# A change to a kernel

A Trainium2 kernel in raw Bass. Each change is traced through the code before it is run; then its result is given, and at the end why.

## The inputs

From the reference program:

~~~python
D_MODEL = 1024
BATCH = 1
SEQ = 1024
DEPTH = 1
DEC_BATCH = 8
DEC_SEQ = 8
PAST_LEN = 8192
PAGE_SIZE = 128
EPS = 1e-6
CONV_W = 4
LRU_WIDTH = D_MODEL
LRU_BLOCKS = 16
LRU_BLOCK = LRU_WIDTH // LRU_BLOCKS
LRU_C = 8.0
GLA_HEADS = 4
GLA_DK = D_MODEL // (2 * GLA_HEADS)
GLA_DV = D_MODEL // GLA_HEADS
GLA_RANK = 16
GLA_TAU = 16.0
GLA_CHUNK = 64
SSD_HEADS = 16
SSD_HEADDIM = D_MODEL // SSD_HEADS
SSD_WIDTH = SSD_HEADS * SSD_HEADDIM
SSD_GROUPS = 2
SSD_STATE = 64
SSD_CHUNK = 64
SSD_CONV_CH = SSD_WIDTH + 2 * SSD_GROUPS * SSD_STATE
MEM_TOKENS = 256
XA_HEADS = 4
XA_HD = D_MODEL // XA_HEADS
D_FF = 256 * (-(-(8 * D_MODEL) // (3 * 256)))
N_BRANCH = 3
IN_SIZES = (LRU_WIDTH, LRU_WIDTH,
            GLA_HEADS * GLA_DK, GLA_HEADS * GLA_DK, GLA_HEADS * GLA_DV, GLA_HEADS * GLA_DV, GLA_RANK,
            SSD_WIDTH, SSD_CONV_CH, SSD_HEADS,
            N_BRANCH * D_MODEL)
N_IN = sum(IN_SIZES)
kernel_name = 'hybrid_lru_gla_ssd_decoder_step'
~~~

The reference program's inputs, by name, type and shape:

~~~text
x_prompt: float32 [1, 1024, 1024]
x_sample: float32 [8, 8, 1024]
mem_prompt: float32 [1, 256, 1024]
state_lru_h: float32 [1, 8, 1024]
state_lru_conv: float32 [1, 8, 3, 1024]
state_gla_S: float32 [1, 8, 4, 128, 256]
state_ssd_h: float32 [1, 8, 16, 64, 64]
state_ssd_conv: float32 [1, 8, 3, 1280]
cache_mem_k: float32 [1, 8, 256, 4, 256]
cache_mem_v: float32 [1, 8, 256, 4, 256]
norm_mix: float32 [1, 1024]
w_in: float32 [1, 1024, 10528]
lru_conv_w: float32 [1, 4, 1024]
lru_conv_b: float32 [1, 1024]
lru_wa: float32 [1, 16, 64, 64]
lru_ba: float32 [1, 1024]
lru_wx: float32 [1, 16, 64, 64]
lru_bx: float32 [1, 1024]
lru_lambda: float32 [1, 1024]
w_lru_out: float32 [1, 1024, 1024]
gla_w_alpha: float32 [1, 16, 512]
gla_b_alpha: float32 [1, 512]
gla_norm: float32 [1, 256]
w_gla_out: float32 [1, 1024, 1024]
ssd_conv_w: float32 [1, 4, 1280]
ssd_conv_b: float32 [1, 1280]
ssd_dt_bias: float32 [1, 16]
ssd_a_log: float32 [1, 16]
ssd_d: float32 [1, 16]
ssd_norm: float32 [1, 1024]
w_ssd_out: float32 [1, 1024, 1024]
w_mix_out: float32 [1, 1024, 1024]
norm_xattn: float32 [1, 1024]
norm_mem: float32 [1, 1024]
w_xq: float32 [1, 1024, 1024]
w_xk: float32 [1, 1024, 1024]
w_xv: float32 [1, 1024, 1024]
w_xo: float32 [1, 1024, 1024]
norm_ffn: float32 [1, 1024]
w_ffn_gate: float32 [1, 1024, 2816]
w_ffn_up: float32 [1, 1024, 2816]
w_ffn_down: float32 [1, 2816, 1024]
norm_final: float32 [1024]
~~~

## The kernel

This version passes the check below. Parts that the changes do not touch are left out, as marked.

~~~python
from contextlib import ExitStack
import concourse.bass as bass
from concourse import mybir
F32 = mybir.dt.float32
F32R = mybir.dt.float32r
ALU = mybir.AluOpType
ACT = mybir.ActivationFunctionType
AX_X = mybir.AxisListType.X
P = 128
D = 1024
DT = D // P
LP = 1024
NB = 8
LS = 8
TS = NB * LS
T = LP + TS
TT = LP // P
GROUPS = [(0, 384), (384, 384), (768, 320)]
# ... lines 19 to 22 left out
SH, HD, NS = 16, 64, 64
# ... lines 24 to 26 left out
XH, XD = 4, 256
PAIRS = NB // 2
MEM_JOBS = [(kind, t) for kind in ("mk", "mv") for t in range(DT)]
MEM_BEHIND = [f"ob2_{t}" for t in range(2, DT - 1)] + [f"mx{t}" for t in range(DT)] + [f"xq{t}" for t in range(1, 4)]
MEM_JOB = dict(zip(MEM_BEHIND, MEM_JOBS))
# ... lines 32 to 48 left out
R_NMIX, R_NX, R_NFFN, R_NFIN, R_NMEM, R_NSSD, R_GLA, NROW = 40, 41, 42, 43, 44, 45, 46, 47
# ... lines 50 to 53 left out
    at = 0
# ... lines 55 to 70 left out
                      + [((_h, TT, p), 16 - 2 * _end // NB) for p in range(NB // 2)] + [((_h, TT, NB), _end)])
OWN_BANK = {}
for _h in range(GH):
# ... lines 74 to 80 stand in the diff
OWN_BANK |= {"pk0": 4, "pk1": 5, "lx0:0": 4, "lg0:0": 5}
# ... lines 82 to 88 stand in the diff
                  + [(("s", _b), 0 if _b in (2, 5) else 12) for _b in range(NB)]
                  + [(("s", NB), 24), (("s", NB + 1), 24)])
LAST = {(g, 2 + 2 * i): 3 * (g - 1) + i for g in (1, 2) for i in range(3)}
OWN_BANK |= {f"fd{FC - 1}_{_t}:{_g}": (_g * DT + _t + 4) % 6 for _t in range(DT) for _g in range(len(GROUPS))}
OWN_BANK |= {f"yt{_c}:{_a}": 2 * (_c % 3) + _a for _c in range(TT + 1) for _a in range(2)}
def plan():
    w, jobs = [], []
    def memory(behind):
        if behind in MEM_JOB:
            kind, t = MEM_JOB[behind]
            use([("x" + kind[1], t * P)], f"{kind}{t}", n=1)
    def gap(key):
        for name, t, g, first, end in GAPS[key]:
            if first == 0:
                jobs.append(f"{name}:{g}")
            if first == 0 and g == 0:
                w.append(("in", C_GATE + int(name[2]) * D + t * P, f"{name}:2"))
    def banks(name, n=len(GROUPS)):
        jobs.extend(f"{name}:{g}" for g in range(n))
    def use(tiles, *names, n=len(GROUPS)):
        for name in names:
            banks(name, n)
        if len(tiles) == 2 and len(w) % SLOTS == SLOTS - 1:
            tiles = tiles[::-1]
        w.extend((*tile, f"{names[-1]}:{n - 1}") for tile in tiles)
    for c in range(TT + 1):
        if c == 2:
            jobs.extend(["pk0", "pk1"])
        banks(f"xt{c}", 2)
    def out_jobs(b, name):
        for t in range(DT):
# ... lines 120 to 122 left out
            if b == 2:
                if t == 0:
                    banks("mt0", 2)
                    banks("mt1", 2)
# ... lines 127 to 129 left out
    jobs[-6:] = [f"{name}:{g}" for g in range(3) for name in ("lx0", "lg0")]
    for t in range(DT):
# ... lines 132 to 135 left out
        banks(f"lr{t}")
        banks(f"li{t}")
# ... lines 138 to 140 left out
    banks("lt", 2)
    out_jobs(0, "lru_out")
    for h in range(GH):
        banks(f"ga{h}")
# ... lines 145 to 149 left out
        banks(f"gt{h}")
        jobs.extend([f"go{h}_0:1", f"go{h}_0:2"])
        for c in range(TT):
            gap((h, c))
            if c + 1 < TT:
                jobs.append(f"go{h}_{c + 1}:2")
            jobs.extend([f"go{h}_{c}:0", f"go{h}_{c + 1}:1"])
        for p in range(NB // 2):
            gap((h, TT, p))
            if p == 0:
                jobs.extend([f"go{h}_{TT}:2", f"go{h}_{TT}:0"])
# ... lines 161 to 163 left out
    jobs.append("dtt")
    for t in range(CT):
        use([("in", C_XBC + t * P)], f"sx{t}")
        if t:
            banks(f"st{t - 1}")
    for t in range(DT):
        use([("in", C_Z + t * P)], f"sz{t}")
# ... lines 171 to 185 stand in the diff
        gap(("s", b))
    for i in range(2):
        gap(("s", NB + i))
    out_jobs(2, "ssd_out")
    for t in range(DT):
        use([("mix", t * P)], f"mx{t}")
        if t == DT - 1:
            banks("vt0", 2)
        memory(f"mx{t}")
        if t in (1, 3):
            banks(f"kt{t // 2}", 2)
    for t in range(DT):
        use([("xq", t * P)], f"xq{t}")
        memory(f"xq{t}")
        if t == 4:
            banks("vt1", 2)
    banks("xs0", 2)
    banks("sk0", 4)
    banks("xs1", 2)
    for c in range(TT):
        banks(f"xp{c}", 2)
        if 1 <= c < PAIRS:
            banks(f"sk{2 * c}", 4)
        if 1 <= c < TT - 1:
            banks(f"xs{c + 1}", 2)
        if 1 <= c <= PAIRS:
            banks(f"sp{c - 1}", 1)
        if c < PAIRS:
            banks(f"sk{2 * c + 1}", 4)
        if 1 <= c < PAIRS:
            banks(f"so{c - 1}", 1)
        if c == PAIRS + 1:
            banks(f"sw{PAIRS - 1}", 1)
        if c in XO_IN:
            jobs.append("xo{}:{}".format(*XO_IN[c]))
        banks(f"xv{c}", 2)
        if 1 <= c < PAIRS:
            banks(f"sw{c - 1}", 1)
        elif c == PAIRS:
            banks(f"so{PAIRS - 1}", 1)
    jobs.append("xo{}:{}".format(*XO_IN[TT]))
    w.extend(("xo", t * P, f"xo{t}:2") for t in XO_ORDER)
    jobs.extend(f"xo{t}:2" for t in XO_ORDER[:2])
    for t in XO_ORDER[2:]:
        banks(f"xo{t}")
# ... lines 231 to 236 left out
    w.extend((("fd", (FC - 1, i), f"fd{FC - 1}_{4 * i + 3}:2") for i in range(2)))
# ... lines 238 to 254 left out
STEP = {name: n + 1 for n, name in enumerate(("eps", "sc", "nb", "dt_raw", "dt_done", "h_zero", "dab", "cz"))}
# ... lines 256 to 260 left out
def build(nc, ins, outs):
    I, O = ins, outs
    ctx = ExitStack()
    with ctx:
        def sb(name, shape, dt=F32):
            return ctx.enter_context(nc.sbuf_tensor(name, shape, dt))
        def sem(name):
            return ctx.enter_context(nc.semaphore(name))
# ... lines 269 to 273 left out
        def at(name, shape, dt, offset):
            return nc.alloc_sbuf_tensor_at(name, shape, dt, offset=base + offset)
        HALF = 4 * DT * T
# ... lines 277 to 290 left out
        XT = at("XT", [P, 2, TT + 1, P], F32, 3 * HALF)
        KM = at("KM", [P, 2, D], F32, 3 * HALF + 8 * (TT + 1) * P)
        MNh = at("MNh", [P, DT, M], F32R, 4 * HALF - 8 * DT * M)
        MNl = at("MNl", [P, DT, M], F32R, 4 * HALF - 4 * DT * M)
        MAh = at("MAh", [P, DT, M], F32R, 4 * (DT - 2) * T)
        MAl = at("MAl", [P, DT, M], F32R, HALF + 4 * (DT - 2) * T)
        Q = at("Q", [P, DT, T], F32, 3 * HALF)
        Fh = at("Fh", [P, 2, 2, T], F32R, 3 * HALF)
        Fl = at("Fl", [P, 2, 2, T], F32R, 3 * HALF + 16 * T)
        Wh = at("Wh", [P, SLOTS, DT, P], F32R, 4 * HALF + 4 * SLOTS * DT * P)
        Wr = at("Wr", [P, SLOTS, DT, P], F32, 4 * HALF)
        Wl = at("Wl", [P, SLOTS, DT, P], F32R, 4 * HALF)
        WK = sb("WK", [P, 8 * WT])
        ident = sb("ident", [P, P])
        ones = sb("ones", [P, P])
        m_le = sb("m_le", [P, P])
        m_gt = sb("m_gt", [P, P])
        m_ch = sb("m_ch", [P, P])
        s_le = sb("s_le", [TS, TS])
        s_gt = sb("s_gt", [TS, TS])
# ... lines 311 to 314 left out
        PV = sb("PV", [P, DT, NROW])
        SMALL = 4 * HALF + 8 * SLOTS * DT * P
# ... lines 317 to 322 left out
        LAM = sb("LAM", [P, 4, DT])
        EPSC = sb("EPSC", [P, 1])
        ST = sb("ST", [P, 48])
        def wk(i, n=WT, off=0):
            return WK[:, i * WT + off:i * WT + off + n]
        PS = ctx.enter_context(nc.psum_tensor("PS", [P, RING, 512], F32))
        PM = ctx.enter_context(nc.psum_tensor("PM", [P, 2, 512], F32))
        DTK = wk(7, 288).rearrange("p (s c h) -> p s c h", s=2, c=TT + 1)
        H_ssd = wk(7, 512, 288)
        CBM = wk(7, 256, 800)
        DBC = wk(7, SH, 1056)
        DTB, ALOG = wk(7, SH, 1072), wk(7, SH, 1088)
        DAB = wk(6, 128, D)
        CZ = wk(6, 512).rearrange("p (b t) -> p b t", b=NB)
        Yhf = at("Yhf", [P, DT, T], F32, 2 * HALF)
        Ylf = at("Ylf", [P, DT, T], F32, 3 * HALF)
        def H_at(c):
            return H_ssd.rearrange("p (h d) -> p h d", d=HD) if c % 2 == 0 else Yhf[:, :, LP:T]
        def XS(c):
            return wk(2 + c % 3, D, P if c % 3 == 0 else 0)
# ... lines 343 to 349 stand in the diff
            return wk(4, 512, q % 2 * 512)[0:P if q < 2 * TT else TS]
        def RM(q):
            c, g = divmod(q, 2)
            n = P if c < TT else TS
            if g == 0:
                return Ylf[0:n, :, c * P:c * P + n]
            return (wk(6) if c < TT else wk(7, 512, 288))[0:n, 0:8 * n].rearrange("p (h i) -> p h i", h=8)
        def pairs(ap):
            return ap.rearrange("p (k a d) -> p k a d", k=4, a=2)
        def XDT(q):
            c, g = divmod(q, 2)
            if g == 0 and c < TT:
                return Yhf[:, 0:4, c * P:(c + 1) * P].rearrange("p k (a d) -> p k a d", a=2)
            if g == 0:
                return Yhf[0:TS, :, LP:T].rearrange("p (k a) d -> p k a d", a=2)
            return pairs(wk(5, 512)) if c < TT else pairs(YT[0:TS, 0:512])
        def XW(q):
            c, g = divmod(q, 2)
# ... lines 368 to 378 left out
        KVl = at("KVl", [P, DT, T], F32, HALF)
        KTs = at("KTs", [P, 2, DT, M], F32, 4 * HALF)
        Ps = at("Ps", [P, 2 * M], F32, 4 * HALF + 8 * DT * M)
        PTs = at("PTs", [P, 4, P], F32, 4 * HALF + 8 * DT * M + 8 * M)
        Os = at("Os", [P, 2 * XD], F32, 4 * HALF + 8 * DT * M + 16 * M)
# ... lines 384 to 389 left out
        for _which, _b, _i, _ in KV_LOADS:
            _loads[_i] += 1
            KV_AT[_which, _b] = (_i, 32 * _loads[_i])
# ... lines 393 to 395 left out
        def first_token(b):
            return LP + LS * min(b, 4)
        def own(b):
            return LP + LS * b - first_token(b)
# ... lines 400 to 438 left out
        x_mid = nc.dram_tensor("x_mid", (DT, P, T), F32, kind="Internal").ap()
        f_scr = nc.dram_tensor("f_scr", (FT, P, T), F32, kind="Internal").ap()
# ... lines 441 to 449 left out
        merged = nc.dram_tensor("merged", (3, DT, P, T), F32, kind="Internal").ap()
        gates = nc.dram_tensor("gates", (2, DT, P, T), F32, kind="Internal").ap()
# ... lines 452 to 457 stand in the diff
        ps_free = [sem(f"ps_free{i}") for i in range(RING)]
        w_loaded = [sem(f"w_loaded{i}") for i in range(SLOTS)]
# ... lines 460 to 474 left out
        def ready(eng, name):
            i, n = JOB[name]
            eng.wait_ge(ps_ready[i], n + 1)
        def read(eng, name):
            i, n = JOB[name]
            eng.wait_ge(ps_free[i], n + 1)
        def free_bank(eng, name):
            i, n = JOB[name]
            if n:
                eng.wait_ge(ps_free[i], n)
# ... lines 485 to 503 left out
        def bank(name):
            return PS[:, JOB[name][0]]
        def done(ins, name):
            ins.then_inc(ps_ready[JOB[name][0]], 1)
        def freed(ins, name):
            ins.then_inc(ps_free[JOB[name][0]], 1)
        n_stores = [0]
        sems = {}
        def S(name):
            if name not in sems:
                sems[name] = sem(name)
            return sems[name]
# ... lines 516 to 533 left out
        def bc(ap, n):
            return ap.unsqueeze(2).broadcast_to([ap.shape[0], ap.shape[1], n])
        def mid(ap, n):
            return ap.unsqueeze(1).broadcast_to([ap.shape[0], n, ap.shape[1]])
        block = ctx.enter_context(nc.Block())
        @block.sync
        def _(sp):
            src = {"in": "w_in", "lru_out": "w_lru_out", "gla_out": "w_gla_out", "ssd_out": "w_ssd_out",
# ... lines 542 to 547 left out
            def first_vectors():
                sp.wait_ge(packs_zero, 2)
                for row, name, n in ((R_CW, "lru_conv_w", CW), (R_CB, "lru_conv_b", 1), (R_BA, "lru_ba", 1),
# ... lines 551 to 553 left out
                    src = I[name][0] if n > 1 else I[name]
                    sp.dma_start(wk(0)[row:row + n, 0:D], src).then_inc(packs, 16)
# ... lines 556 to 643 left out
            def link(ins):
                chain[0] += 1
                ins.then_inc(masks, 1)
                pool.wait_ge(masks, chain[0])
# ... lines 648 to 758 left out
        def _(pe):
# ... lines 760 to 819 left out
            def project_memory(behind, Rh, Rl):
                if behind not in MEM_JOB:
                    return
                kind, t = MEM_JOB[behind]
# ... lines 824 to 950 left out
            for h in range(GH):
# ... lines 952 to 988 left out
                def outer(c):
                    if h or c:
                        pe.wait_ge(S("s_upd"), 16 * h + c)
                    pe.matmul(PM[:, 0, 0:256], KEt[0:64, c, :], V[0:64, c, :], start=True, stop=True).then_inc(S("ds"), 1)
# ... lines 993 to 1021 left out
                for p in range(NB // 2):
                    fill((h, TT, p))
                    pe.wait_ge(S("s_upd"), 16 * h + TT + 2 * p)
                    if p == 0:
                        free_bank(pe, f"{name}:2")
                    for b in (2 * p, 2 * p + 1):
                        mm = pe.matmul(PM[:, 0, 0:256] if b % 2 == 0 else bank(f"{name}:2")[:, 0:256], KEm[:, b, :],
# ... lines 1029 to 1031 left out
                        else:
                            done(mm, f"{name}:2")
                    if p == 0:
                        read(pe, f"{name}:1")
                        free_bank(pe, f"{name}:0")
                        pe.matmul(bank(f"{name}:0")[0:n, 0:DV], att(c)[0:n, 0:n], V[0:n, c, :], start=True, stop=False,
                                  skip_group_check=True)
                    for b in (2 * p, 2 * p + 1):
# ... lines 1040 to 1044 left out
                        else:
                            done(mm, f"{name}:0")
# ... lines 1047 to 1056 left out
            free_bank(pe, "dtt")
            for c in range(TT + 1):
                n = P if c < TT else TS
                mm = turn(bank("dtt")[0:n, c * SH:(c + 1) * SH], wk(6)[0:SH, c * P:c * P + n], SH)
            done(mm, "dtt")
# ... lines 1062 to 1066 left out
            for t in range(DT + 1):
                if t < DT:
                    project(f"sz{t}", FIRST_W["in", C_Z + t * P], Hh, Hl)
                if t:
# ... lines 1071 to 1079 stand in the diff
                            done(mm, f"qt:{k // 4}")
            def sums(c):
                n = P if c < TT else TS
                cols = slice(c * P, c * P + n)
                le, gt = (m_le, m_gt) if c < TT else (s_le, s_gt)
# ... lines 1085 to 1091 stand in the diff
                    pe.wait_ge(S("cbm"), c)
                def c_dot_b(g):
                    return pe.matmul(PM[0:n, 0, 160 + g * P:160 + g * P + n], bT[64 * g:64 * g + 64, cols],
                                     cT[64 * g:64 * g + 64, cols], start=True, stop=True)
                c_dot_b(0)
                pe.matmul(PM[0:n, 0, 0:16], le[:], da, start=True, stop=True)
                pe.matmul(PM[0:n, 0, 16:32], gt[:], da, start=True, stop=True)
                if c < TT:
                    pe.matmul(PM[:, 0, 32:48], ones[:], da, start=True, stop=True).then_inc(S("cb0"), 1)
                else:
                    pe.wait_ge(S("dve_step"), STEP["dab"])
                    pe.matmul(PM[:, 0, 32:160], ones[0:n], DAB[0:n], start=True, stop=True)\
# ... lines 1104 to 1119 stand in the diff
                cols = slice(c * P, c * P + n)
                name = f"sy{q}"
                pe.wait_ge(S("m"), q + 1)
                pe.wait_ge(S("xdt"), q + 1)
                if c < TT:
                    if g == 0:
                        if c:
                            read(pe, f"sy{q - 1}:2")
                        else:
                            pe.wait_ge(S("dve_step"), STEP["h_zero"])
                    else:
                        free_bank(pe, f"{name}:2")
# ... lines 1132 to 1134 left out
                        done(mm, f"{name}:2")
                    free_bank(pe, f"{name}:1")
                    done(pe.matmul(bank(f"{name}:1")[0:n].rearrange("p (h d) -> p h d", d=HD),
                                   cT[64 * g:64 * g + 64, cols], H_at(c)[64 * g:64 * g + 64],
                                   start=True, stop=True), f"{name}:1")
                free_bank(pe, f"{name}:0")
                for h in range(8):
                    mm = pe.matmul(bank(f"{name}:0")[0:n, h * HD:(h + 1) * HD], RM(q)[:, h], XDT(q)[:, h // 2, h % 2],
                                   start=True, stop=True)
                done(mm, f"{name}:0")
            def turn_y(q):
# ... lines 1146 to 1148 left out
                    pe.wait_ge(S("sy_lo"), q)
                for k in range(4):
                    mm = turn(PM[:, y_bank(q), k * P:k * P + n], YZ(q)[:, k * P:(k + 1) * P], n)
# ... lines 1152 to 1159 stand in the diff
                products(q)
# ... lines 1161 to 1168 stand in the diff
                pe.wait_ge(S(f"h_in{b % 2}"), 16 * 2 * (b // 2 + 1))
                free_bank(pe, name)
                for k in range(4):
                    mm = turn(bank(name)[:, k * P:(k + 1) * P], wk(0, P, b % 2 * 512 + k * P), P)
                done(mm, name)
            turn_state(0)
            read(pe, f"sy{2 * TT - 1}:2")
            free_bank(pe, "po")
            for k in range(4):
# ... lines 1178 to 1184 stand in the diff
                if b == 0:
                    pe.wait_ge(S("wx2"), 2)
                free_bank(pe, name)
# ... lines 1188 to 1190 left out
                done(mm, name)
# ... lines 1192 to 1194 left out
                if b == 0:
                    pe.wait_ge(S("dve_step"), STEP["cz"])
                    pe.wait_ge(S("sc_exp"), TT + 1)
                    pe.wait_ge(S("cbm"), TT + 1)
                    pe.wait_ge(S("sy_lo"), 2 * TT)
                for g in range(2):
                    mm = pe.matmul(PM[0:TS, g, :], CZ[64 * g:64 * g + 64, b, :],
# ... lines 1202 to 1208 left out
                free_bank(pe, name)
                for k in range(4):
                    mm = turn(bank(name)[:, k * P:(k + 1) * P], wk(2, P, b % 2 * 512 + k * P), P)
                done(mm, name)
# ... lines 1213 to 1219 left out
            def turn_kv(name, src, last):
                read(pe, f"{last}:0")
                for m in range(2):
                    free_bank(pe, f"{name}:{m}")
                    for t in range(4):
                        mm = turn(bank(f"{name}:{m}")[:, t * P:(t + 1) * P], src[:, t, m * P:(m + 1) * P], P)
                    done(mm, f"{name}:{m}")
            for t in range(DT):
                name, w = f"mx{t}", FIRST_W["mix", t * P]
                pe.wait_ge(w_split, w + 1)
                if t == 0:
                    for g in range(3):
                        free_bank(pe, f"mx0:{g}")
# ... lines 1233 to 1459 left out
        def _(act):
            chain = [0]
            def link(ins):
                chain[0] += 1
                ins.then_inc(act_chain, 1)
                act.wait_ge(act_chain, chain[0])
# ... lines 1466 to 1474 left out
            def store(dst, src):
                n_stores[0] += 1
                act.dma_start(dst, src).then_inc(stored, 16)
# ... lines 1478 to 1502 left out
            def copy_product(behind):
                kind, t = MEM_JOB[behind]
# ... lines 1505 to 1574 left out
            for c in range(3):
                act.dma_start(XS(c), x_rows(c)).then_inc(S(f"x_in{c}"), 16)
                if c == 0:
                    act.dma_start(GAIN, I["norm_mix"].broadcast_to([P, D])).then_inc(S("gain_in"), 16)
# ... lines 1579 to 1585 left out
            def roots_x(c):
# ... lines 1587 to 1589 left out
                if c == 0:
                    act.wait_ge(S("dve_step"), STEP["eps"])
# ... lines 1592 to 1602 left out
            act.activation(LAM[:, 0], LAM[:, 0], ACT.Exp, scale=-1.0).then_inc(S("act_step"), 1)
# ... lines 1604 to 1623 left out
            for t in range(DT):
# ... lines 1625 to 1629 left out
                if t == 0:
                    act.wait_ge(S("dve_step"), STEP["sc"])
# ... lines 1632 to 1680 left out
            for h in range(GH):
# ... lines 1682 to 1687 left out
                act.wait_ge(S("dve_step"), STEP["nb"])
                for g, (t0, n) in enumerate(GROUPS):
                    ready(act, f"{name}:{g}")
                    act.activation(A[0][:, t0:t0 + n], bank(f"{name}:{g}")[:, 0:n], ACT.Abs,
                                   bias=PV[:, h, R_GLA:R_GLA + 1])
                    freed(act.activation(A[1][:, t0:t0 + n], bank(f"{name}:{g}")[:, 0:n], ACT.Relu,
                                         bias=LAM[:, 3, h:h + 1], scale=-1.0), f"{name}:{g}")
# ... lines 1695 to 1697 left out
                act.activation(A[0], A[0], ACT.Ln, bias=1.0).then_inc(S("gl_ln"), 1)
# ... lines 1699 to 1703 left out
                act.activation(A[3], A[1], ACT.Exp, scale=1.0 / 16).then_inc(S("gl_exp"), 1)
                act.wait_ge(S("gl_d"), h + 1)
                act.activation(A[0], A[0], ACT.Exp, scale=-1.0 / 16).then_inc(S("gl_ed"), 1)
# ... lines 1707 to 1734 left out
                for c in range(TT + 1):
# ... lines 1736 to 1758 left out
                    act.activation(st, st, ACT.Sqrt, bias=EPSC[0:n], scale=1.0 / DV).then_inc(S("g_std"), 1)
# ... lines 1760 to 1767 left out
            act.dma_start(wk(6)[0:SH, 0:T], dt_scr).then_inc(S("dt_in"), 16)
            act.dma_start(DTB, I["ssd_dt_bias"].broadcast_to([P, SH])).then_inc(S("dt_in"), 16)
            act.dma_start(ALOG, I["ssd_a_log"].broadcast_to([P, SH])).then_inc(S("dt_in"), 16)
            act.dma_start(DBC, I["ssd_d"].broadcast_to([P, SH])).then_inc(S("dt_in"), 16)
            out_jobs(1)
            DT0, DT1 = wk(7, 144, 288), wk(7, 144, 432)
            act.wait_ge(S("dve_step"), STEP["dt_raw"])
# ... lines 1775 to 1777 left out
            act.activation(DT0, DT0, ACT.Exp, scale=-1.0).then_inc(S("act_step"), 1)
# ... lines 1779 to 1795 left out
            def put_turned(name, dst, scratch, t, signal):
                for a in range(3):
                    read(act, f"{name}:{a}")
                act.dma_start(scratch[0:LP, t * P:(t + 1) * P].rearrange("(c p) n -> p c n", p=P),
                              dst[:, 0:8]).then_inc(S(signal), 16)
                act.dma_start(scratch[LP:T, t * P:(t + 1) * P], dst[0:TS, 8]).then_inc(S(signal), 16)
# ... lines 1802 to 1810 left out
            for t in range(CT):
# ... lines 1812 to 1814 left out
                for g, (t0, n) in enumerate(GROUPS):
                    np_ = min(n, LP - t0)
# ... lines 1817 to 1820 left out
                freed(act.activation(xin_s[:, :, HIST:], bank(f"{name}:2")[:, LP - 768:T - 768]
# ... lines 1822 to 1834 left out
            for t in range(DT):
# ... lines 1836 to 1842 left out
                if t:
                    put_z(t - 1)
# ... lines 1845 to 1858 stand in the diff
            put_z(DT - 1)
            for i in range(2):
                act.wait_ge(S(f"z_put{i}"), 32 * 4)
            act.wait_ge(stored, 16 * n_stores[0])
            def load_z(q):
                c, g = divmod(q, 2)
# ... lines 1865 to 1868 left out
            def load_xs(q):
                c, g = divmod(q, 2)
# ... lines 1871 to 1873 left out
            def state_in(b):
                src = I["state_ssd_h"][0, b].rearrange("(g k h) p n -> g (h p) k n", g=2, k=4)
                dst = wk(0, 512, b % 2 * 512).rearrange("p (k g n) -> p k g n", k=4, g=2)
                for g in range(2):
                    act.dma_start(dst[:, :, g], src[g]).then_inc(S(f"h_in{b % 2}"), 16)
            def state_out(dst, src, signal):
                d = dst.rearrange("(g k h) p n -> g (h p) k n", g=2, k=4)
                s = src.rearrange("p (k g n) -> p k g n", k=4, g=2)
                for g in range(2):
                    act.dma_start(d[g], s[:, :, g]).then_inc(signal, 16)
            def exp_sums(c):
# ... lines 1885 to 1890 stand in the diff
                        ins = act.activation(EL(c)[64 * g:64 * g + 64, 0:8], PM[64 * g:64 * g + 64, 0, 32 + 8 * g:40 + 8 * g],
                                             ACT.Exp)
# ... lines 1893 to 1907 stand in the diff
                st = ST[0:n, 28 + q % 2:29 + q % 2]
                link(act.activation(YT[0:n, 0:512], YZ(q), ACT.Square, scale=0.5, accum_out=st))
                act.activation(st, st, ACT.Sqrt, bias=EPSC[0:n], scale=1.0 / 512).then_inc(S("y_std"), 1)
            def hi_y(q):
                c, g = divmod(q, 2)
                n = P if c < TT else TS
                act.wait_ge(S("y_turned"), q + 1)
                for k in range(4):
                    ins = act.activation(Yh[:, 4 * g + k, c * P:c * P + n], PM[:, y_bank(q), k * P:k * P + n], ACT.Copy,
                                         scale=PV[:, 4 * g + k, R_NSSD:R_NSSD + 1])
                ins.then_inc(S("sy_hi"), 1)
            load_z(0)
# ... lines 1920 to 1928 stand in the diff
                    exp_sums(q // 2 + 1)
# ... lines 1930 to 1942 stand in the diff
            def copy_state(b):
                name = f"si{b}"
# ... lines 1945 to 1949 left out
                    read(act, f"ub{b - 2}")
                freed(act.activation(wk(1, 512, b % 2 * 512), bank(name), ACT.Copy), name)
# ... lines 1952 to 1957 stand in the diff
                    ready(act, "po")
                    freed(act.activation(SO[1], bank("po"), ACT.Copy), "po")
# ... lines 1960 to 1967 stand in the diff
                    if b == 1:
                        act.wait_ge(S("y_turned"), 2 * TT)
# ... lines 1970 to 1980 left out
            ready(act, f"sy{q + 1}:0")
# ... lines 1982 to 2005 left out
            def roots(i):
                for part, (t0, n) in enumerate(SUM_GROUPS):
                    act.wait_ge(S("nrm_mm"), 3 * i + part + 1)
                    act.activation(SQ[i][:, t0:t0 + n], PM[:, part % 2, 0:n], ACT.Sqrt, bias=EPSC[:], scale=1.0 / D)\
# ... lines 2010 to 2087 left out
            def sample_probs(j):
# ... lines 2089 to 2091 left out
                for i in range(2):
                    col = 4 * (j % 2) + i
                    ins = act.activation(Ps[:, i * M:(i + 1) * M], PM[:, j % 2, i * M:(i + 1) * M], ACT.Exp,
                                         bias=ST[:, col:col + 1], scale=XD ** -0.5,
# ... lines 2096 to 2133 left out
            def factor_hi(name, k, src, scale=1.0):
                act.activation(OPERAND[name][0][:, k], src, ACT.Copy, scale=scale).then_inc(S_late("op_hi"), 1)
# ... lines 2136 to 2215 left out
            act.dma_start(GAIN_OUT, I["norm_final"].unsqueeze(0).broadcast_to([P, D])).then_inc(S("gain_in"), 16)
            for c in range(3, FC):
                features_hi(c)
            for c in range(TT + 1):
# ... lines 2220 to 2225 left out
                act.activation(st, st, ACT.Sqrt, bias=EPSC[0:n], scale=1.0 / D).then_inc(S("nrm_std"), 1)
            act.wait_ge(stored, 16 * n_stores[0])
        @block.vector
        def _(dve):
            chain = [0]
            def link(ins):
                chain[0] += 1
                ins.then_inc(dve_chain, 1)
                dve.wait_ge(dve_chain, chain[0])
# ... lines 2235 to 2240 left out
            def scale_memory():
                dve.wait_ge(S("act_step"), STEP["mem_std"])
# ... lines 2243 to 2298 left out
            dve.memset(EPSC[:], EPS).then_inc(S("dve_step"), 1)
# ... lines 2300 to 2341 left out
            dve.wait_ge(S("act_step"), STEP["lam_exp"])
# ... lines 2343 to 2346 left out
            dve.tensor_scalar(SC[:, :, 1:3], PV[:, :, R_BA:R_BX + 1], 0.5, None, MUL).then_inc(S("dve_step"), 1)
# ... lines 2348 to 2394 left out
            dve.tensor_scalar(LAM[:, 3, 0:GH], PV[:, 0:GH, R_GLA], -1.0, None, MUL).then_inc(S("dve_step"), 1)
            def chunks(ap, size):
                return ap.rearrange("p (a c) -> p a c", c=size)
            for h in range(GH):
# ... lines 2399 to 2434 left out
                dve.tensor_tensor(QZ, mid(QT[:, LP:T], NB), seqm[:], MUL).then_inc(S("s_zero"), 1)
# ... lines 2436 to 2444 left out
                dve.tensor_tensor(KEm, mid(KEt[0:TS, 8], NB), bc(seqcol[:], DK), MUL).then_inc(S("kem"), 1)
# ... lines 2446 to 2518 left out
            dve.tensor_tensor(DTK[:, 0, 0:TT, :], turned[:, 0:TT, :], mid(DTB, TT), ADD)
            freed(dve.tensor_tensor(DTK[0:TS, 0, TT, :], turned[0:TS, TT, :], DTB[0:TS], ADD), "dtt")
            read(dve, "dtt")
            dve.memset(DTK[:, 1], 0.0).then_inc(S("dve_step"), 1)
            dve.wait_ge(S("dve_step"), STEP["dt_raw"])
            dve.wait_ge(S("act_step"), STEP["dt_exp"])
            tl = [wk(7, 144, 288 + 144 * i) for i in range(5)]
            atanh_of(tl[0], tl[2], tl[3], tl[4])
            dt = DTK[:, 0].rearrange("p c h -> p (c h)")
            link(stt(dt, tl[2], 2.0, tl[1], MUL, ADD))
            link(dve.tensor_scalar(tl[2], dt, -1.0, None, MUL))
            dve.tensor_tensor(DTK[:, 1], tl[2].rearrange("p (c h) -> p c h", c=TT + 1), mid(ALOG, TT + 1), MUL)\
                .then_inc(S("dve_step"), 1)
            dve.wait_ge(S("dve_step"), STEP["dt_done"])
            xin = wk(3)
            xin_p = xin[:, 0:HIST + LP]
            xin_s = xin[:, HIST + LP:HIST + LP + NB * (HIST + LS)].rearrange("p (b c) -> p b c", b=NB)
# ... lines 2536 to 2560 left out
            dve.memset(H_ssd, 0.0).then_inc(S("dve_step"), 1)
            dve.wait_ge(S("dve_step"), STEP["h_zero"])
            def heads(ap):
                return ap.rearrange("p (h d) -> p h d", d=HD)
            def tile_sums(c):
                n = P if c < TT else TS
                le = m_le if c < TT else s_le
                dve.wait_ge(S("sc_exp"), c + 1)
                dve.tensor_tensor(WJ(c)[0:n], EC(c)[0:n, 16:32], DTK[0:n, 0, c, :], MUL).then_inc(S("wj"), 1)
# ... lines 2570 to 2587 stand in the diff
                ins.then_inc(dve_chain, 1)
                return chain[0]
            def outputs(q):
                c, g = divmod(q, 2)
                n = P if c < TT else TS
                hs = slice(8 * g, 8 * g + 8)
                name = f"sy{q}"
                y = YT[0:n, 0:512] if c < TT else wk(0, 512, 512 * g)[0:n]
                ready(dve, f"{name}:0")
                if c < TT:
                    ready(dve, f"{name}:1")
                    freed(dve.tensor_tensor(heads(y), heads(bank(f"{name}:1")[0:n]), bc(EC(c)[0:n, hs], HD), MUL),
                          f"{name}:1")
                    if g == 0:
                        kept = mark(dve.tensor_tensor(H_at(c + 1), H_at(c), bc(EL(c)[:, 0:8], HD), MUL))
# ... lines 2603 to 2621 left out
            def split_y(q):
                c, g = divmod(q, 2)
# ... lines 2624 to 2626 left out
                for k in range(4 * g, 4 * g + 4):
                    ins = stt(Yl[:, k, cols], PM[:, y_bank(q), k % 4 * P:k % 4 * P + n], PV[:, k, R_NSSD:R_NSSD + 1],
                              Yh[:, k, cols].bitcast(F32), MUL, SUB)
                ins.then_inc(S("sy_lo"), 1)
            for b in range(NB):
# ... lines 2632 to 2663 stand in the diff
                    ready(dve, f"uc{b - 2}")
                dve.tensor_scalar(wk(5 + b % 2, P, D)[0:TS], b_tok[0:TS, TT, :], seqcol[:, b:b + 1], None, MUL)\
                    .then_inc(S("bm"), 1)
# ... lines 2667 to 2670 left out
                for g in range(2):
                    r = slice(64 * g, 64 * g + 64)
                    kept = mark(dve.tensor_tensor(heads(new[r]), heads(wk(1, 512, b % 2 * 512)[r]),
                                                  bc(EL(TT)[r, b * SH + 8 * g:b * SH + 8 * g + 8], HD), MUL))
# ... lines 2675 to 2681 stand in the diff
            y_state = [mark(dve.tensor_tensor(heads(wk(0, 512, 512 * g)[0:TS]), heads(PM[0:TS, g, :]),
                                              bc(EC(TT)[0:TS, 8 * g:8 * g + 8], HD), MUL)) for g in range(2)]
            outputs(q)
# ... lines 2685 to 2738 left out
            def probs(c):
# ... lines 2740 to 2745 left out
                dve.tensor_tensor(p, p, bc(sums, M), MUL).then_inc(S("x_p"), 1)
# ... lines 2747 to 2767 left out
            def sample_probs(j):
# ... lines 2769 to 2772 left out
                dve.tensor_tensor(p, p, bc(sums, M), MUL).then_inc(S("sp_p"), 1)
# ... lines 2774 to 3031 left out
    ins = {name: nc.dram_tensor(f"in_{name}", arrays[f"in_{name}"].shape, F32, kind="ExternalInput").ap()
           for name in _INS}
# ... lines 3034 to 3037 left out
~~~

## The check

Each version is built for the chip and then run in the instruction-level simulator with its race detector on. The run must end, and the outputs must be finite and agree with the reference within bounds. A version can fail by a data race, a semaphore race, a deadlock, NaN or inf, wrong values, a read of memory that it has not written, or a refusal by the build. The simulator fills memory that was never written with NaN and refuses most reads of bytes that still belong to an earlier tile.

## Change 1, to the kernel above

~~~diff
--- before.py
+++ after.py
@@ -74,7 +74,7 @@
     for _c in range(TT + 1):
         OWN_BANK |= {f"go{_h}_{_c}:0": _c % 2, f"go{_h}_{_c}:1": 2, f"go{_h}_{_c}:2": 3}
 for _q in range(2 * TT):
-    OWN_BANK |= {f"sy{_q}:{_i}": _i for _i in range(3)} | {f"ss{_q}:{_i}": 3 + _i for _i in range(2)}
+    OWN_BANK |= {f"sy{_q}:{_i}": _i for _i in range(3)}
 for _b in range(NB):
     OWN_BANK |= {f"si{_b}": _b % 2, f"ub{_b}": 2 + _b % 2, f"uc{_b}": 4}
 OWN_BANK |= {f"xt{_c}:{_i}": 2 * (_c % 2) + _i for _c in range(TT + 1) for _i in range(2)}
@@ -82,7 +82,7 @@
 FIRST_GAPS = {4: ("lx0", 0, 12), 5: ("lx0", 12, 24), 6: ("lg0", 0, 12), 7: ("lg0", 12, 24)}
 OWN_BANK |= {f"{_name}{_h}:{_g}": _banks[_g] for _h in range(1, GH) for _g in range(len(GROUPS))
              for _name, _banks in (("ga", (1, 2, 4)), ("gq", (0, 3, 5)), ("gk", (1, 2, 4)))}
-OWN_BANK |= {"po": 4, f"ss{2 * TT}:0": 3, f"ss{2 * TT + 1}:0": 3, f"sy{2 * TT}:0": 0, f"sy{2 * TT + 1}:0": 1}
+OWN_BANK |= {"po": 4, f"sy{2 * TT}:0": 0, f"sy{2 * TT + 1}:0": 1}
 OWN_BANK |= {f"og2_{_t}:{_g}": 5 if _t else _g for _t in range(DT) for _g in range(len(GROUPS))}
 OWN_BANK |= {f"og1_{_t}:{_g}": 4 + (_t * len(GROUPS) + _g) % 2 for _t in range(DT) for _g in range(len(GROUPS))}
 GAPS |= gap_parts(2, range(DT), [(("q", -1, 0), 72)] + [(("q", _q, _i), 12) for _q in range(2 * TT) for _i in range(2)]
@@ -171,15 +171,11 @@
         banks(f"zt{t - 1}" if t else "qt")
     banks(f"zt{DT - 1}")
     gap(("q", -1, 0))
-    banks("ss0", 2)
-    banks("ss1", 2)
     for q in range(2 * TT):
         banks(f"sy{q}", 2 + q % 2)
         gap(("q", q, 0))
-        if q + 2 <= 2 * TT:
-            banks(f"ss{q + 2}", 2 if q + 2 < 2 * TT else 1)
         gap(("q", q, 1))
-    jobs.extend(["si0", "po", f"ss{2 * TT + 1}:0"])
+    jobs.extend(["si0", "po"])
     q = 2 * TT
     for b in range(NB):
         jobs.extend([f"ub{b}"] + ([f"si{b + 1}"] if b + 1 < NB else [f"sy{q}:0", f"sy{q + 1}:0"]) + [f"uc{b}"])
@@ -343,7 +339,10 @@
         def EC(c):
             return wk(4, 32, D + 48 * (c % 2))
         def WJ(c):
+            return wk(4, 16, D + 48 * (c % 2) + 16)
+        def CJ(c):
             return wk(4, 16, D + 48 * (c % 2) + 32)
+        CUT = at("CUT", [P, T], F32, 3 * HALF)
         def EL(c):
             return wk(4, 16, D + 96 + 16 * (c % 2)) if c < TT else wk(3, 128, D)
         def YZ(q):
@@ -452,6 +451,7 @@
         def stage(t):
             return YA[:, 2 * DT - 2 + t % 2] if t < 2 * (GH - 1) else wk(3)[:, 0:T]
         dt_scr = nc.dram_tensor("dt_scr", (SH, T), F32, kind="Internal").ap()
+        cum_scr = nc.dram_tensor("cum_scr", (TT + 1, SH, P), F32, kind="Internal").ap()
         x_scr = nc.dram_tensor("x_scr", ((TT + 1) * P, D), F32, kind="Internal").ap()
         z_scr = nc.dram_tensor("z_scr", ((TT + 1) * P, D), F32, kind="Internal").ap()
         ps_ready = [sem(f"ps_ready{i}") for i in range(RING)]
@@ -1071,9 +1071,14 @@
                     read(pe, f"sz{t - 1}:2")
                     turn_tile(f"zt{t - 1}", wk(3 + (t - 1) % 2))
                 else:
+                    pe.wait_ge(S("dve_step"), STEP["dt_done"])
+                    for c in range(TT):
+                        pe.matmul(PM[0:SH, c // 4, c % 4 * P:(c % 4 + 1) * P], DTK[:, 1, c, :], m_le[:], start=True, stop=True)
                     pe.wait_ge(S("sconv"), CT)
+                    free_bank(pe, "qt:2")
+                    pe.matmul(bank("qt:2")[0:SH, 256:256 + TS], DTK[0:TS, 1, TT, :], s_le[:], start=True, stop=True)
                     for k in range(CT):
-                        if k % 4 == 0:
+                        if k % 4 == 0 and k < 8:
                             free_bank(pe, f"qt:{k // 4}")
                         mm = turn(bank(f"qt:{k // 4}")[0:27, (k % 4) * P:(k % 4 + 1) * P], CQ[:, k, :], P)
                         if k % 4 == 3 or k == CT - 1:
@@ -1085,7 +1090,7 @@
                 da = DTK[0:n, 1, c, :]
                 if c == 0:
                     pe.wait_ge(S("s_act"), CT)
-                    pe.wait_ge(S("dve_step"), STEP["dt_done"])
+                    read(pe, "qt:2")
                     read(pe, f"st{CT - 2}:2")
                 else:
                     pe.wait_ge(S("sc_exp"), c)
@@ -1104,16 +1109,6 @@
                         .then_inc(S("cb0"), 1)
                 pe.wait_ge(S("cb0"), c + 1)
                 c_dot_b(1).then_inc(S("sums"), 1)
-            def decays(q):
-                n = P if q < 2 * TT else TS
-                gt = m_gt if q < 2 * TT else s_gt
-                name = f"ss{q}"
-                pe.wait_ge(S("r"), q + 1)
-                m = 512 // n
-                for i in range(8 // m):
-                    free_bank(pe, f"{name}:{i}")
-                    done(pe.matmul(bank(f"{name}:{i}")[0:n].rearrange("p (h i) -> p h i", i=n), gt[:],
-                                   RM(q)[:, i * m:(i + 1) * m], start=True, stop=True), f"{name}:{i}")
             def products(q):
                 c, g = divmod(q, 2)
                 n = P if c < TT else TS
@@ -1152,8 +1147,6 @@
                 mm.then_inc(S("y_turned"), 1)
             sums(0)
             fill(("q", -1, 0))
-            decays(0)
-            decays(1)
             for q in range(2 * TT):
                 if q % 2 == 0:
                     sums(q // 2 + 1)
@@ -1161,8 +1154,6 @@
                 if q:
                     turn_y(q - 1)
                 fill(("q", q, 0))
-                if q + 2 <= 2 * TT:
-                    decays(q + 2)
                 fill(("q", q, 1))
             def turn_state(b):
                 name = f"si{b}"
@@ -1178,7 +1169,6 @@
                 mm = turn(bank("po")[:, k * P:(k + 1) * P], H_ssd[:, k * P:(k + 1) * P], P)
             done(mm, "po")
             turn_y(2 * TT - 1)
-            decays(2 * TT + 1)
             for b in range(NB):
                 name = f"ub{b}"
                 pe.wait_ge(S("bm"), b + 1)
@@ -1845,14 +1835,18 @@
                     continue
                 tails = [wk(7, 768, 288)[0:27], YT[0:27, 0:512]]
                 ready(act, "qt:0")
+                act.activation(CUT[0:SH, 0:LP].rearrange("h (a t) -> h a t", a=2), PM[0:SH], ACT.Copy)
                 freed(act.activation(tails[0][:, 0:512], bank("qt:0")[0:27], ACT.Copy), "qt:0")
                 ready(act, "qt:1")
                 act.activation(tails[0][:, 512:768], bank("qt:1")[0:27, 0:256], ACT.Copy)
                 freed(act.activation(tails[1][:, 0:256], bank("qt:1")[0:27, 256:512], ACT.Copy), "qt:1")
                 ready(act, "qt:2")
+                act.activation(CUT[0:SH, LP:T], bank("qt:2")[0:SH, 256:256 + TS], ACT.Copy)
                 freed(act.activation(tails[1][:, 256:512], bank("qt:2")[0:27, 0:256], ACT.Copy), "qt:2")
                 for a in range(3):
                     read(act, f"qt:{a}")
+                store(cum_scr[0:TT].rearrange("c h t -> h c t"), CUT[0:SH, 0:LP].rearrange("h (c t) -> h c t", c=TT))
+                store(cum_scr[TT, :, 0:TS], CUT[0:SH, LP:T])
                 for tail, cols in zip(tails, (slice(0, 768), slice(768, SCC))):
                     store(O["p_ssd_conv"][0, 0, :, cols], tail[0:3])
                     store(O["s_ssd_conv"][0].rearrange("b k f -> (b k) f")[:, cols], tail[3:27])
@@ -1885,6 +1879,7 @@
                 n = P if c < TT else TS
                 m = 16 if c < TT else 128
                 act.wait_ge(S("sums"), c + 1)
+                act.activation(CJ(c)[0:n], PM[0:n, 0, 0:16], ACT.Copy)
                 act.activation(EC(c)[0:n], PM[0:n, 0, 0:32], ACT.Exp)
                 if c < TT:
                     for g in range(2):
@@ -1893,15 +1888,21 @@
                 else:
                     ins = act.activation(EL(c), PM[:, 0, 32:32 + m], ACT.Exp)
                 ins.then_inc(S("sc_exp"), 1)
+            def load_sums(q):
+                c, g = divmod(q, 2)
+                n = P if c < TT else TS
+                src = cum_scr[c, 8 * g:8 * g + 8, 0:n].unsqueeze(0).broadcast_to([n, 8, n])
+                act.dma_start(RM(q), src).then_inc(S("sums_in"), 16)
             def exp_decays(q):
-                n = P if q < 2 * TT else TS
-                name = f"ss{q}"
-                m = 512 // n
-                for i in range(8 // m):
-                    ready(act, f"{name}:{i}")
-                    freed(act.activation(RM(q)[:, i * m:(i + 1) * m],
-                                         bank(f"{name}:{i}")[0:n].rearrange("p (h i) -> p h i", i=n), ACT.Exp),
-                          f"{name}:{i}")
+                c, g = divmod(q, 2)
+                n = P if c < TT else TS
+                act.wait_ge(S("sums_in"), 16 * (q + 1))
+                act.wait_ge(S("sc_exp"), c + 1)
+                for h in range(8):
+                    ins = act.activation(RM(q)[:, h], RM(q)[:, h], ACT.Relu, scale=-1.0,
+                                         bias=CJ(c)[0:n, 8 * g + h:8 * g + h + 1])
+                link(ins)
+                act.activation(RM(q), RM(q), ACT.Exp, scale=-1.0).then_inc(S("decay"), 1)
             def roots_y(q):
                 n = P if q < 2 * TT else TS
                 act.wait_ge(S("y_gated"), q + 1)
@@ -1920,9 +1921,10 @@
             load_z(1)
             load_xs(0)
             load_xs(1)
+            load_sums(0)
             exp_sums(0)
             exp_decays(0)
-            exp_decays(1)
+            load_sums(1)
             copy_gates_by_group(("q", -1, 0))
             for q in range(2 * TT):
                 if q % 2 == 0:
@@ -1930,13 +1932,14 @@
                 if q == 2 * TT - 1:
                     for b in range(2):
                         state_in(b)
+                exp_decays(q + 1)
                 if q:
                     hi_y(q - 1)
                     load_z(q + 1)
-                if q + 2 <= 2 * TT:
-                    exp_decays(q + 2)
                 act.wait_ge(S("x_used"), q + 1)
                 load_xs(q + 2)
+                if q + 2 <= 2 * TT:
+                    load_sums(q + 2)
                 roots_y(q)
                 copy_gates_by_group(("q", q, 1))
             SO = [wk(4, 512, 512), wk(6, 512, 512)]
@@ -1952,6 +1955,8 @@
             for b in range(NB + 1):
                 if b == 0:
                     ready(act, f"sy{2 * TT - 1}:1")
+                if b == 1:
+                    exp_decays(2 * TT + 1)
                 if b < NB:
                     copy_state(b)
                 if b == 0:
@@ -1960,8 +1965,8 @@
                     read(act, "po")
                     n_stores[0] += 2
                     state_out(O["p_ssd_h"][0, 0], SO[1], stored)
+                    load_sums(2 * TT + 1)
                     hi_y(2 * TT - 1)
-                    exp_decays(2 * TT + 1)
                 if b:
                     name = f"uc{b - 1}"
                     ready(act, name)
@@ -2570,18 +2575,11 @@
                 for g in range(2):
                     ins = dve.tensor_tensor(CBM[0:n, g * P:g * P + n], PM[0:n, 0, 160 + g * P:160 + g * P + n], le[:], MUL)
                 ins.then_inc(S("cbm"), 1)
-            def decay_steps(q):
-                c, g = divmod(q, 2)
-                n = P if c < TT else TS
-                le = m_le if c < TT else s_le
-                dve.tensor_tensor(RM(q), bc(DTK[0:n, 1, c, 8 * g:8 * g + 8], n), mid(le[:], 8), MUL)\
-                    .then_inc(S("r"), 1)
             def matrices(q):
                 c, g = divmod(q, 2)
                 n = P if c < TT else TS
                 dve.wait_ge(S("cbm"), c + 1)
-                for i in range(2 if c < TT else 1):
-                    read(dve, f"ss{q}:{i}")
+                dve.wait_ge(S("decay"), q + 1)
                 dve.tensor_tensor(RM(q), RM(q), mid(CBM[0:n, g * P:g * P + n], 8), MUL).then_inc(S("m"), 1)
             def mark(ins):
                 chain[0] += 1
@@ -2632,32 +2630,24 @@
                 ins = dve.tensor_scalar(DAB[0:TS, b * SH:(b + 1) * SH], DTK[0:TS, 1, TT, :], seqcol[:, b:b + 1],
                                         None, MUL)
             ins.then_inc(S("dve_step"), 1)
-            decay_steps(0)
             tile_sums(0)
-            decay_steps(1)
             matrices(0)
-            matrices(1)
             for q in range(2 * TT):
                 if q % 2:
                     name, new = f"sy{q}:2", H_at(q // 2 + 1)
                     ready(dve, name)
                     freed(dve.tensor_tensor(new, new, heads(bank(name)), ADD), name)
                 ready(dve, f"sy{q}:0")
-                if q + 2 <= 2 * TT:
-                    decay_steps(q + 2)
                 if q:
                     dve.wait_ge(S("y_std"), q)
                 outputs(q)
                 if q % 2 == 0:
                     tile_sums(q // 2 + 1)
-                if q + 2 <= 2 * TT:
-                    matrices(q + 2)
+                matrices(q + 1)
                 if q:
                     split_y(q - 1)
                 scale_y(q)
             dve.tensor_tensor(CZ, mid(wk(1)[:, LP:T], NB), seqm[:], MUL).then_inc(S("dve_step"), 1)
-            ready(dve, "po")
-            decay_steps(2 * TT + 1)
             for b in range(NB):
                 if b >= 2:
                     ready(dve, f"ub{b - 2}")
@@ -2675,7 +2665,7 @@
                 dve.wait_ge(dve_chain, kept)
                 ready(dve, f"ub{b}")
                 freed(dve.tensor_tensor(new, new, bank(f"ub{b}"), ADD), f"ub{b}")
-                if b == 0:
+                if b == 1:
                     matrices(2 * TT + 1)
             q = 2 * TT
             dve.wait_ge(S("si_mm"), NB)
~~~

### Trace

1. Hunks in order.
   - Bank map and plan: the `ss` names and jobs go.
   - Layout: `WJ(c)` moves onto columns 16:32 of `EC(c)`; `CJ(c)` takes the old `WJ` columns; `CUT` [P, T] sits at `3 * HALF`; `cum_scr` is new DRAM.
   - PE: prefix sums of `DTK[:, 1]` go into `PM` and `qt:2`; `sums(0)` waits on `qt:2`; `decays` goes.
   - ACT: copies to `CUT`, two stores, a `CJ` copy, `load_sums` on `sums_in`, and a rewritten `exp_decays` on `decay`.
   - DVE: `decay_steps` goes; `matrices` waits on `decay` and moves from `q + 2` to `q + 1`; the last one moves to `b == 1`.

2. Is the new formula right? `DTK[:, 1, c, :]` [128, 16] against `m_le` gives a [16, 128] prefix sum over tokens. `CJ` copies `PM[0:n, 0, 0:16]`, which is `le` against `da`: the same sum with tokens on partitions. `Relu` with `scale=-1.0` and that bias gives max(cum_j - cum_i, 0), and `Exp` with -1 gives the decay for i >= j. For i < j it gives 1, which the `le` mask in `CBM` removes. The formula agrees.

3. PSUM. Eight tiles go to `PM[0:SH, c // 4, c % 4 * P...]`: two banks of 512 columns. The sample tile takes columns 256:320 of `qt:2`; the turns k = 8, 9 take 0:256. `free_bank(pe, "qt:2")` now precedes the loop, so `k < 8` skips no needed wait. A matmul's start flag clears bits and not data, by the PSUM page of the Trainium skill, and nothing accumulates here. ACT reads `PM` before its `freed` on `qt:2`, and `sums(0)` has `read(pe, "qt:2")`. That orders the overwrite.

4. Does `dt_done` still guard PE? It moved from `sums(0)` to the block ahead of the prefix matmuls, so it is now earlier on the same queue.

5. `CUT` and DRAM. The stores read `CUT` and write `cum_scr`; `act.wait_ge(stored, 16 * n_stores[0])` precedes `load_sums(0)`, which covers both the DRAM read and the overwrite of `Ylf`. `CUT` also shares bytes with `XT[:, 0]`. Whether `XT` stages the turned z tiles lies in lines left out, so nothing is concluded from that.

6. `sums_in`. Load 0 is followed by a wait for 16, then load 1. Trip 0 waits for 32 before issuing load 2; trip 7 waits for 144 before issuing load 9; trip 15 waits for 272, covering loads 0 to 16. Load 17 follows `po` and is waited for as 288. Only one load is in flight at any wait, so partial increments cannot mix.

7. Does a load overwrite `RM` still in use? `load_sums(3)` in trip 1 writes `wk(6)`, which `products(1)` reads. ACT first runs `hi_y(0)`, which waits for `y_turned` 1; PE issues `turn_y(0)` after `products(1)`, and matmuls complete in program order. `RM(17)` lies on `H_ssd`; `ready(act, "po")` comes after PE's turns of it. Both are ordered.

8. `WJ` in place. `tile_sums` reads `EC[:, 16:32]` and writes the same columns; `outputs` takes only `EC(c)[0:n, hs]`, inside 0:16. The readers of `XW` are in left-out lines. `CJ` is written and read on ACT, with `sc_exp` at `c + 1` waited for between.

9. `CBM` under the new order. It is one buffer: `CBM = wk(7, 256, 800)`, with columns `g * P` for g = 0, 1 and no index on c. `tile_sums(c)` writes both halves, then increments `cbm` to c + 1. `matrices(q)` reads half g after `dve.wait_ge(S("cbm"), c + 1)`.
   - Before the change, DVE issued `tile_sums(0)`, `matrices(0)`, `matrices(1)`; trip 0 issued `tile_sums(1)` then `matrices(2)`, and trip 1 `matrices(3)`. Both halves were consumed before the next tile replaced them.
   - Now DVE issues `tile_sums(0)`, `matrices(0)`; trip 0 issues `outputs(0)`, `tile_sums(1)`, then `matrices(1)`. The last has c = 0, g = 1, but `CBM` columns 128:256 now get tile 1's product.

10. Could something delay the write in `tile_sums(1)`? It needs `sc_exp` 2 and PE's `sums(1)`; it is ahead of `matrices(1)` on one queue. So tile 0's second half is replaced in every schedule. Middle trip q = 8: `tile_sums(5)` precedes `matrices(9)`, which wants tile 4. Trip 14: `tile_sums(8)` rewrites rows 0:64, in columns 0:64 and 128:192, before `matrices(15)` wants tile 7. All eight prompt tiles have wrong second-half heads.

11. Is the read at least ordered after that write? `matrices(1)` waits for `cbm` 1, met since `tile_sums(0)`; the new write raises it to 2. Its other wait is `decay` 2, from `exp_decays(1)` on ACT, whose own waits are `sums_in` 32 and `sc_exp` 1. ACT does nothing there that depends on `tile_sums(1)`'s `CBM` write. So one VectorE instruction writes `CBM` and the next reads it with no semaphore between them. The VectorE page of the Trainium skill says the drain does not make a same-engine read after write safe, and the kernel uses `link`, `mark` and `dve_step` waits for just such pairs. That is an unordered access pair.

12. The tail. `exp_decays(17)` comes at the start of ACT's b = 1; DVE's `matrices(17)` ends its b = 1, and PE's products for 16 and 17 come at the end of the sample jobs. Tile 8 is the last `tile_sums`, so `CBM` is right there. No cycle of waits appears.

13. Weighing. The order `tile_sums(q // 2 + 1)` then `matrices(q + 1)` breaks the single `CBM` buffer on every schedule. It would give wrong finite numbers in the second group's heads. The same read is also unordered with the write just before it, since its `cbm` count belongs to the previous tile. With the race detector on, that pair should be reported in trip 0, before outputs are compared. The forecast is a data race first, with wrong values behind it.

Verdict before the run: it fails with a data race (chance of passing: 3 in 100).

### Result

The version failed with a data race.

~~~text
RaceCondition: Single-core race (core 0)
READ(WK) without proper synchronization with prior op WRITE(WK) which is DVE instruction #870, but this READ is only synchronized with DVE instructions through #866.
Prior Instruction I-27628 : DVE TensorTensor out=[dt.float32@WK_set+8992:[[9216, 128], [1, 128]]] in=[dt.float32@PM_set+288:[[1024, 128], [1, 128]], dt.float32@m_le_set:[[128, 128], [1, 128]]] op=AluOpType.mult  update:S[cbm]++1
Current Instruction I-27631 : DVE TensorTensor wait:S[decay]>=2 out=[dt.float32@WK_set+6912:[[9216, 128], [1, 1024]]] in=[dt.float32@WK_set+6912:[[9216, 128], [1, 1024]], dt.float32@WK_set+8992:[[9216, 128], [0, 8], [1, 128]]] op=AluOpType.mult  update:S[m]++1
~~~

## Trying a fix

Steps 9 and 11 found this fault. Write I-27628, DVE #870, is `tile_sums(1)` filling `CBM` columns 128:256. Read I-27631, waiting `decay` 2, is `matrices(1)`, synchronized only through #866. The moved `matrices(q + 1)` must precede that refill, and the refill must wait for its read.

~~~diff
--- before.py
+++ after.py
@@ -2642,7 +2642,8 @@
                     dve.wait_ge(S("y_std"), q)
                 outputs(q)
+                matrices(q + 1)
                 if q % 2 == 0:
+                    dve.wait_ge(S("m"), q + 2)
                     tile_sums(q // 2 + 1)
-                matrices(q + 1)
                 if q:
                     split_y(q - 1)
~~~

Each tile's second half is now read before `tile_sums` replaces it, and `m` at q + 2 is exactly the count after `matrices(q + 1)`. Its `decay` needs ACT's `exp_sums(q // 2 + 1)`, whose PE sums wait only for the earlier `cbm` count, so no cycle appears. The remaining risk is a second fault in later trips or the sample tail, where left-out readers of `WJ` and the reused `RM(17)` bytes cannot be checked fully. Chance of passing: 77 in 100.

The patched version passed the check.

The run confirms that, with `matrices(q + 1)` ahead of `tile_sums`, no race or wrong value remains; the patched version was not run on a chip. The patch cures the fault and keeps the change, but `tile_sums` now stands behind the `decay` wait. The added `m` wait was not tested alone; it could stand inside `tile_sums`, before the `CBM` writes, leaving `WJ` free. The forecast's "wait only for the earlier `cbm` count" is false: `sums` also waits for `sc_exp` at c.

## Why change 1 failed

A count of at least c + 1 on `cbm` names tile c's write only while that is the last write issued. In the older kernel `matrices(q + 2)` ran two ahead, so both halves were read before the rewrite. A chip would be harmed: program order feeds tile 1's half to tile 0 wherever the read is not stale, and the VectorE page of the Trainium skill denies that the drain orders such a read.

The trace in hindsight. The forecast before the first run was right. Steps 9 to 11 decided it, and they hold. Step 12's place for the products of 16 and 17 rests on the `sy` jobs in the plan, which stand just ahead of `uc7`, as the PE call is not printed there; step 5's doubt about z staging and step 8's `XW` readers rest on left-out lines. The pass of the patched version, which keeps `CUT`, `sums_in` and the in-place `WJ`, closes these doubts for the simulator. The second fault that step 13 expected, wrong values in the second group's heads, is absent from the patched version, since its `matrices(q + 1)` comes first.

To carry over. When a consumer is moved later past the producer of the next tile, list each buffer it reads that has no tile index, or a tile index that wraps, and check that the count it waits for belongs to the last write to those bytes issued before it.
